# A change to a kernel

A Trainium2 kernel in raw Bass. Each change is traced through the code before it is run; then its result is given, and at the end why.

## The inputs

From the reference program:

~~~python
D_MODEL = 1024
BATCH = 1
SEQ = 256
DEPTH = 1
HA_HEADS = 8
HA_DK = 128
HA_DV = 128
CHUNK = 64
LRU_WIDTH = 1024
LRU_HEADS = 4
LRU_BLOCK = LRU_WIDTH // LRU_HEADS
CONV_WIDTH = 4
RG_C = 8.0
N_EXPERTS = 32
TOP_K = 4
D_FF = 1024
SWIGLU_LIMIT = 7.0
SWIGLU_ALPHA = 1.702
EPS = 1e-5
_IN_SIZES = (HA_HEADS * HA_DK, HA_HEADS * HA_DK, HA_HEADS * HA_DV, HA_HEADS * HA_DV,
             LRU_WIDTH, LRU_WIDTH, D_MODEL, D_MODEL)
IN_COLS = sum(_IN_SIZES)
kernel_name = "hgrn2_rglru_gated_merge_moe_block"
_drawn_inputs = setup_inputs
def setup_inputs(seed: int = 0) -> dict:
    key = jax.random.key(seed)
    ks = jax.random.split(key, 24)
    f32 = jnp.float32
    HK = HA_HEADS * HA_DK
    HV = HA_HEADS * HA_DV
    def nrm(k, shape, scale):
        return jax.random.normal(k, shape, f32) * scale
    a0 = jax.random.uniform(ks[11], (DEPTH, LRU_WIDTH), f32, 0.9, 0.999)
    s0 = a0 ** (1.0 / RG_C)
    lru_lambda = jnp.log(s0) - jnp.log1p(-s0)
    return {
        "x": nrm(ks[0], (BATCH, SEQ, D_MODEL), 1.0),
        "norm_mix": 1.0 + nrm(ks[1], (DEPTH, D_MODEL), 0.02),
        "w_in": nrm(ks[2], (DEPTH, D_MODEL, IN_COLS), D_MODEL ** -0.5),
        "lb_raw": nrm(ks[3], (DEPTH + 1, HK), 0.1),
        "gn_w": 1.0 + nrm(ks[4], (DEPTH, HV), 0.02),
        "conv_w": nrm(ks[5], (DEPTH, CONV_WIDTH, LRU_WIDTH), CONV_WIDTH ** -0.5),
        "conv_b": nrm(ks[6], (DEPTH, LRU_WIDTH), 0.01),
        "w_rg_a": nrm(ks[7], (DEPTH, LRU_HEADS, LRU_BLOCK, LRU_BLOCK), LRU_BLOCK ** -0.5),
        "b_rg_a": nrm(ks[8], (DEPTH, LRU_WIDTH), 0.01),
        "w_rg_x": nrm(ks[9], (DEPTH, LRU_HEADS, LRU_BLOCK, LRU_BLOCK), LRU_BLOCK ** -0.5),
        "b_rg_x": nrm(ks[10], (DEPTH, LRU_WIDTH), 0.01),
        "lru_lambda": lru_lambda,
        "w_proj_a": nrm(ks[12], (DEPTH, HV, D_MODEL), HV ** -0.5),
        "w_proj_b": nrm(ks[13], (DEPTH, LRU_WIDTH, D_MODEL), LRU_WIDTH ** -0.5),
        "w_out": nrm(ks[14], (DEPTH, D_MODEL, D_MODEL), D_MODEL ** -0.5),
        "norm_ffn": 1.0 + nrm(ks[15], (DEPTH, D_MODEL), 0.02),
        "w_router": nrm(ks[16], (DEPTH, D_MODEL, N_EXPERTS), D_MODEL ** -0.5),
        "b_router": nrm(ks[17], (DEPTH, N_EXPERTS), 0.01),
        "w_gu": nrm(ks[18], (DEPTH, N_EXPERTS, D_MODEL, 2 * D_FF), D_MODEL ** -0.5),
        "b_gu": nrm(ks[19], (DEPTH, N_EXPERTS, 2 * D_FF), 0.01),
        "w_down": nrm(ks[20], (DEPTH, N_EXPERTS, D_FF, D_MODEL), D_FF ** -0.5),
        "b_down": nrm(ks[21], (DEPTH, N_EXPERTS, D_MODEL), 0.01),
        "norm_final": 1.0 + nrm(ks[22], (D_MODEL,), 0.02),
    }
def setup_inputs(seed=0):
    import zlib
    import numpy as np
    out = dict(_drawn_inputs(seed))
    spreads = {}
    factors = {'lb_raw': 4.677,
     'gn_w': 2.864,
     'b_rg_a': 26.421,
     'b_rg_x': 22.068,
     'b_gu': 8.0,
     'b_down': 8.0,
     'norm_final': 7.979}
    for name, (base, spread) in spreads.items():
        noise = np.random.default_rng([zlib.crc32(name.encode()), seed]).standard_normal(out[name].shape)
        drawn = base * np.exp(spread * noise) if base else spread * noise
        out[name] = __import__('jax').numpy.asarray(drawn.astype(out[name].dtype))
    for name, factor in factors.items():
        out[name] = (out[name] * factor).astype(out[name].dtype)
    return out
~~~

## The kernel

This version passes the check below. Parts that the changes do not touch are left out, as marked.

~~~python
from contextlib import ExitStack
import numpy as np
import concourse.bass as bass
from concourse import mybir
P = 128
D = 1024
T = 256
TA = T // P
KC = D // P
HEADS = 8
CH = 64
NCH = T // CH
LH = 4
LB = 2
NE = 32
TOPK = 4
SLOTS = 64
PASSES = T // SLOTS
LIMIT = 7.0
ALPHA = 1.702
EPS = 1e-5
CONV = 4
RG_C = 8.0
RING = 12
TILE_F = 2048
E_TILES = 12
HG_TILES = 2 * HEADS
LRU_TILES = 3 * LH
MERGE_TILES = 2 * KC
OUT_TILES = 4
MIX_TILES = HG_TILES + LRU_TILES + MERGE_TILES + OUT_TILES
assert MIX_TILES % RING == 0 and E_TILES == RING
C_NMIX, C_NFFN, C_GN, C_CW, C_CB, C_BA, C_BX, C_LAM, C_LB0, C_LB1 = (8 * i for i in (0, 1, 2, 3, 7, 8, 9, 10, 11, 12))
N_VEC = 104
K_ID, K_MEAN, K_RESET, K_IOTA, K_TRI, K_ONE, K_WRAP, K_END = 0, 128, 256, 512, 640, 768, 896, 896 + NE + 1
ORDER = [("qf", h) if i == 0 else ("vg", h) for h in range(HEADS) for i in range(2)]
# ... lines 37 to 43 left out
TILE = {name: t for t, name in enumerate(ORDER)}
def build(nc, x, vecs, consts, causal, mixw, w_router, b_router, w_gu, b_gu, w_down, b_down, norm_final, out):
# ... lines 46 to 48 left out
    ALU = mybir.AluOpType
    ACT = mybir.ActivationFunctionType
    AX = mybir.AxisListType
    ctx = ExitStack()
    with ctx:
        def sb(name, shape, dt=f32):
            return ctx.enter_context(nc.sbuf_tensor(name, shape, dt))
        def sem(name):
            return ctx.enter_context(nc.semaphore(name))
        ring = sb("ring", [P, RING, TILE_F])
        cst = sb("cst", [P, K_END])
        causal_m = sb("causal_m", [P, P], i32)
# ... lines 61 to 64 left out
        reset_m = cst[:, K_RESET:K_RESET + T]
# ... lines 66 to 70 left out
        xn = sb("xn", [P, TA, D])
        hT = sb("hT", [P, KC, T])
        oA = sb("oA", [P, KC, T])
        oB = sb("oB", [P, KC, T])
        merged = sb("merged", [P, KC, T])
        ss = sb("ss", [P, 8])
        PSB = [ctx.enter_context(nc.psum_tensor(f"psb{i}", [P, 512], f32)) for i in range(8)]
        full = [sem(f"ring_full{i}") for i in range(RING)]
        tile_done = sem("tile_done")
        x_in = [sem(f"x_in{a}") for a in range(TA)]
        small_in = sem("small_in")
        causal_in = sem("causal_in")
        late_in = sem("late_in")
        out_done = sem("out_done")
        def slot_of(t):
            return t % RING
# ... lines 87 to 89 left out
        xn_ready = sem("xn_ready")
# ... lines 91 to 95 left out
        sigq_ready, sigf_ready, sigg_ready = sem("sigq_ready"), sem("sigf_ready"), sem("sigg_ready")
        qs_ready = sem("qs_ready")
        f_ready = sem("f_ready")
        lnf_ready = sem("lnf_ready")
        bcum_ready = sem("bcum_ready")
        exps_ready = sem("exps_ready")
        kq_ready = sem("kq_ready")
        v_ready = sem("v_ready")
        gs_ready = sem("gs_ready")
        st1_done = sem("st1_done")
        sc_ready = sem("sc_ready")
        st2_done = sem("st2_done")
        state_ready = sem("state_ready")
        o_done = sem("o_done")
        osq_ready = sem("osq_ready")
        o_copied = sem("o_copied")
        ms_done = sem("ms_done")
        r_ready = sem("r_ready")
        oA_ready = sem("oA_ready")
        xb_copied = sem("xb_copied")
        xc_ready = sem("xc_ready")
        rsig_ready = sem("rsig_ready")
        tanh_ready = sem("tanh_ready")
        w_ready = sem("w_ready")
        decay_ready = sem("decay_ready")
        mult_ready = sem("mult_ready")
        gsq_ready = sem("gsq_ready")
# ... lines 123 to 126 left out
        m_ready = sem("m_ready")
        x1_ready = sem("x1_ready")
        yo_done = sem("yo_done")
# ... lines 130 to 133 left out
        mask_ready = sem("mask_ready")
# ... lines 135 to 156 left out
        scr = {}
# ... lines 158 to 162 left out
        q_in, k_in, k_dec = sb("q_in", [P, T]), sb("k_in", [P, T]), sb("k_dec", [P, T])
        gs = [sb(f"gs{i}", [P, T]) for i in range(2)]
        o_sb = [sb(f"o_sb{i}", [P, T]) for i in range(2)]
        v_sb = [sb(f"v_sb{i}", [P, TA, P]) for i in range(2)]
        decs = [sb(f"decs{i}", [P, NCH]) for i in range(2)]
        kdT = sb("kdT", [P, TA, P])
        sc_sb = sb("sc_sb", [P, TA, P])
        S_sb = sb("S_sb", [P, NCH - 1, P])
        dv = sb("dv", [P, 96])
        LBV, OML, C8, NC8, Y8, T0, T1, T2, T3, T4 = (8 * i for i in range(10))
        xpad = sb("xpad", [P, LB, T + CONV - 1])
        xc = sb("xc", [P, LB, T])
        LR = [sb(f"lr{i}", [P, LB, T]) for i in range(8)]
        wr = sb("wr", [P, KC, NE])
        br = sb("br", [P, NE])
# ... lines 178 to 180 left out
        lg = sb("lg", [P, TA, NE])
# ... lines 182 to 202 left out
        ysb = LR[3][:, :, :].rearrange("p b n -> p (b n)")
        def v1(c):
            return vec[:, c:c + 1]
        def d1(c):
            return dv[:, c:c + 1]
# ... lines 208 to 218 left out
            def load_expert(it, e):
                for i in range(E_TILES):
                    sp.wait_ge(tile_done, it * E_TILES + (MIX_TILES - RING + i + 1))
                    src = (w_gu[e, i] if i < KC else
                           w_down[e, 2 * P * (i - KC):2 * P * (i - KC + 1), :].rearrange("(b p) n -> p b n", p=P))
                    dst = ring[:, i, :] if i < KC else ring[:, i, :].rearrange("p (b n) -> p b n", b=2)
                    sp.dma_start(dst, src).then_inc(full[i], 16)
# ... lines 226 to 238 left out
        def _(pool):
            pool.dma_start(causal_m[:, :], causal).then_inc(causal_in, 16)
            pool.dma_start(wr[:, :, :], w_router).then_inc(late_in, 16)
            pool.dma_start(br[:, :], b_router).then_inc(late_in, 16)
            pool.wait_ge(tile_done, MIX_TILES - OUT_TILES)
            pool.dma_start(ysb, b_down).then_inc(late_in, 16)
            pool.dma_start(nfin, norm_final).then_inc(late_in, 16)
            pool.dma_start(bgu, b_gu).then_inc(late_in, 16)
        @block.tensor
        def _(pe):
            def arrived(t):
                pe.wait_ge(full[slot_of(t)], 16 * (t // RING + 1))
            def wblk(t, b, k):
                o = b * D + k * P
                return ring[:, slot_of(t), o:o + P]
            def transposes(a, bank0):
                for kb in range(2):
                    for k4 in range(4):
                        k = 4 * kb + k4
                        last = nc.tensor.transpose(PSB[bank0 + kb][:, k4 * P:(k4 + 1) * P], xn[:, a, k * P:(k + 1) * P],
                                                   ident)
                    last.then_inc(xT_done, 1)
# ... lines 261 to 264 left out
            def proj_T(bank, col, t, b, rhs):
                for k in range(KC):
                    last = nc.tensor.matmul(PSB[bank][:, col:col + T], wblk(t, b, k), rhs[:, k, :],
                                            start=(k == 0), stop=(k == KC - 1))
                return last
# ... lines 270 to 343 left out
            def two_blocks(bank, t):
                arrived(t)
                proj_T(bank, 0, t, 0, hT)
                proj_T(bank, T, t, 1, hT).then_inc(tile_done, 1)
            for n in range(LH):
                bk, nbk = 4 * (n % 2), 4 * ((n + 1) % 2)
# ... lines 350 to 367 left out
                for g in range(2):
                    for j in range(LB):
                        for i in range(LB):
                            o = g * 512 + i * T + j * P
                            last = nc.tensor.matmul(PSB[bk + 2 + g][:, j * T:(j + 1) * T], ring[:, slot_of(t), o:o + P],
                                                    xc[:, i, :], start=(i == 0), stop=(i == LB - 1))
                last.then_inc(tile_done, 1)
                if n + 1 < LH:
                    if n >= 1:
                        pe.wait_ge(oB_ready, n)
                    two_blocks(nbk + 1, TILE["gate", n + 1])
            pe.wait_ge(oA_ready, HEADS)
            pe.wait_ge(oB_ready, LH - 1)
            for m in range(KC):
                t = TILE["mgate", m]
                bk = 2 * (m % 2)
                if m >= 2:
                    pe.wait_ge(m_ready, m - 1)
                two_blocks(bk, t)
                arrived(t + 1)
                proj_T(bk + 1, 0, t + 1, 0, oA)
                if m == 0:
                    pe.wait_ge(oB_ready, LH)
                proj_T(bk + 1, T, t + 1, 1, oB).then_inc(tile_done, 1)
            pe.wait_ge(m_ready, KC)
            for a in range(TA):
                for i in range(OUT_TILES):
                    t = TILE["out", i]
                    if a == 0:
                        arrived(t)
                    for k2 in range(2):
                        k = 2 * i + k2
                        for n2 in range(2):
                            o = k2 * D + n2 * 512
                            last = nc.tensor.matmul(PSB[2 * a + n2][:, :], merged[:, k, a * P:(a + 1) * P],
                                                    ring[:, slot_of(t), o:o + 512], start=(k == 0), stop=(k == KC - 1))
                    if a == 0 and i == OUT_TILES - 1:
                        last.then_inc(yo_done, 1)
                    elif a == TA - 1:
                        last.then_inc(tile_done, 1)
            pe.wait_ge(late_in, 80)
            for a in range(TA):
                pe.wait_ge(xn_ready, TA + a + 1)
                transposes(a, 4)
                pe.wait_ge(hT_ready, 2 * (TA + a + 1))
                if a == 1:
                    pe.wait_ge(mask_ready, 1)
                for k in range(KC):
                    last = nc.tensor.matmul(PSB[6][:, a * NE:(a + 1) * NE], hT[:, k, a * P:(a + 1) * P], wr[:, k, :],
                                            start=(k == 0), stop=(k == KC - 1))
                last.then_inc(lg_done, 1)
            pe.wait_ge(mask_ready, 2)
            nc.tensor.matmul(PSB[7][:, 0:NE], tri_m, mask[:, 0, :], start=True, stop=True)
            nc.tensor.matmul(PSB[7][:, NE:2 * NE], ones_m, mask[:, 0, :], start=True, stop=False)
            nc.tensor.matmul(PSB[7][:, NE:2 * NE], tri_m, mask[:, 1, :], start=False, stop=True)
            nc.tensor.matmul(PSB[7][:, 2 * NE:3 * NE], ones_m, mask[:, 0, :], start=True, stop=False)
            nc.tensor.matmul(PSB[7][:, 2 * NE:3 * NE], ones_m, mask[:, 1, :], start=False, stop=True).then_inc(rank_done, 1)
            def gather(it):
                pe.wait_ge(sel_ready, it + 1)
                for k in range(KC):
                    for a in range(TA):
                        last = nc.tensor.matmul(PSB[7][:, k * SLOTS:(k + 1) * SLOTS], xn[:, a, k * P:(k + 1) * P],
                                                sel[:, a, :], start=(a == 0), stop=(a == TA - 1))
                last.then_inc(gath_done, 1)
            def scatter(last_one=False):
                for a in range(TA):
                    for n2 in range(2):
                        r = n2 * SLOTS
                        last = nc.tensor.matmul(PSB[2 * a + n2][:, :], gT[r:r + SLOTS, a * P:(a + 1) * P],
                                                ysb[r:r + SLOTS, :], start=False, stop=False, skip_group_check=True)
                    if last_one:
                        last.then_inc(moe_done, 1)
                return last
# ... lines 441 to 500 left out
        def _(act):
            step = [0]
            def link(ins):
                step[0] += 1
                ins.then_inc(act_step, 1)
                act.wait_ge(act_step, step[0])
            def ln_exp_tables():
                nc.scalar.preload_act_table_set("natural_log_exp_and_others")
            def rstd(src, c, junk):
                link(nc.scalar.activation(junk, src, ACT.Square, accum_out=ss[:, c:c + 1]))
                link(nc.scalar.activation(ss[:, c:c + 1], ss[:, c:c + 1], ACT.Ln, scale=1.0 / D, bias=eps_t[:, :]))
                return nc.scalar.activation(ss[:, c:c + 1], ss[:, c:c + 1], ACT.Exp, scale=-0.5)
# ... lines 513 to 520 left out
            S = scr
# ... lines 522 to 567 left out
            XSQ, ARG, SIG, RS, IG, AD, TH, W = LR
            def copy_branch(n):
                act.wait_ge(tile_done, TILE["xb", n] + 1)
                if n >= 1:
                    act.wait_ge(xc_ready, n)
                nc.scalar.activation(xpad[:, :, CONV - 1:], PSB[4 * (n % 2)][:, :].rearrange("p (b n) -> p b n", b=LB),
                                     ACT.Copy).then_inc(xb_copied, 1)
            copy_branch(0)
            for n in range(LH):
                bk = 4 * (n % 2)
                act.wait_ge(tile_done, TILE["gate", n] + 1)
                if n >= 1:
                    act.wait_ge(oB_ready, n)
                nc.scalar.activation(XSQ[:, :, :], PSB[bk + 1][:, :].rearrange("p (b n) -> p b n", b=LB),
                                     ACT.Square).then_inc(gsq_ready, 1)
                if n + 1 < LH:
                    copy_branch(n + 1)
                act.wait_ge(tile_done, TILE["rg", n] + 1)
                for g, (dst, bc) in enumerate(((RS, C_BA), (IG, C_BX))):
                    for j in range(LB):
# ... lines 588 to 594 left out
                act.wait_ge(garg_ready, n + 1)
                nc.scalar.activation(SIG[:, :, :], ARG[:, :, :], ACT.Sigmoid, scale=1.5957691216057308).then_inc(gsig_ready, 1)
                ln_exp_tables()
                for j in range(LB):
                    last = nc.scalar.activation(AD[:, j, :], RS[:, j, :], ACT.Exp, scale=d1(C8 + LB * n + j))
                last.then_inc(decay_ready, 1)
                act.wait_ge(w_ready, n + 1)
                link(nc.scalar.activation(W[:, :, :], W[:, :, :], ACT.Ln))
                nc.scalar.activation(W[:, :, :], W[:, :, :], ACT.Exp, scale=0.5).then_inc(mult_ready, 1)
            for m in range(KC):
                act.wait_ge(tile_done, TILE["mgate", m] + 1)
                if m >= 2:
                    act.wait_ge(m_ready, m - 1)
                nc.scalar.activation(msig[m % 2], PSB[2 * (m % 2)][:, :], ACT.Sigmoid).then_inc(msig_ready, 1)
            ln_exp_tables()
            for a in range(TA):
                act.wait_ge(x1_ready, 2 * a + 2)
                rstd(xn[:, a, :], 2 + a, junk).then_inc(ssq_ready, 1)
            for a in range(TA):
                act.wait_ge(negmax_ready, a + 1)
                nc.scalar.activation(e4[:, a, 0:TOPK], top[:, a, 0:TOPK], ACT.Exp, bias=e4[:, a, 4:5],
                                     accum_out=e4[:, a, 5:6]).then_inc(e4_ready, 1)
            act.wait_ge(gT_done, 1)
            nc.scalar.activation(gT[:, :], PSB[6][:, 0:T], ACT.Copy).then_inc(gT_ready, 1)
            def expert(it):
                act.wait_ge(glu_ready, it + 1)
                act.wait_ge(act_ready, it + 1)
                nc.scalar.activation(sg[:, :], glu[:, :], ACT.Sigmoid, scale=ALPHA).then_inc(sig_ready, 1)
                act.wait_ge(gT_done, it + 2)
                nc.scalar.activation(gT[:, :], PSB[6][:, 0:T], ACT.Copy).then_inc(gT_ready, 1)
                act.wait_ge(tile_done, it * E_TILES + (MIX_TILES + E_TILES))
                nc.scalar.activation(ysb[:, :], PSB[6][:, :], ACT.Copy).then_inc(y_ready, 1)
            with act.Fori(0, NE) as e:
# ... lines 628 to 635 left out
            for a in range(TA):
                act.wait_ge(x2_ready, 2 * a + 2)
                rstd(x_t[:, a, :], 4 + a, xn[:, a, :]).then_inc(frs_ready, 1)
        @block.vector
        def _(dve):
            V = nc.vector
            chain = {"sem": dve_step, "n": 0}
            def link(ins):
                chain["n"] += 1
                ins.then_inc(chain["sem"], 1)
                dve.wait_ge(chain["sem"], chain["n"])
# ... lines 647 to 650 left out
            link(V.memset(ranks[:, :, PASSES * NE:], -1.0))
            V.memset(gates[:, :, PASSES * NE:], 0.0).then_inc(vec_ready, 1)
            dve.wait_ge(small_in, 32)
            lam = vec[:, C_LAM:C_LAM + 8]
            c8 = lambda c: dv[:, c:c + 8]
            link(V.tensor_scalar(c8(T0), lam, -1.0, None, ALU.mult))
            link(V.tensor_tensor(c8(Y8), lam, c8(T0), ALU.max))
            V.tensor_tensor(c8(LBV), vec[:, C_LB0:C_LB0 + 8], vec[:, C_LB1:C_LB1 + 8], ALU.subtract).then_inc(vec_ready, 1)
            def normed(src, c, a):
                dve.wait_ge(ssq_ready, c + a + 1)
                V.tensor_scalar(xn[:, a, :], src[:, a, :], ss[:, c + a:c + a + 1], None, ALU.mult).then_inc(xn_ready, 1)
            def fill_hT(a, bank0, c_norm, count):
                for kb in range(2):
                    dve.wait_ge(xT_done, count + kb + 1)
                    w = vec[:, c_norm + 4 * kb:c_norm + 4 * kb + 4].unsqueeze(2).to_broadcast([P, 4, P])
                    V.tensor_tensor(hT[:, 4 * kb:4 * kb + 4, a * P:(a + 1) * P],
                                    PSB[bank0 + kb][:, :].rearrange("p (k t) -> p k t", k=4), w, ALU.mult).then_inc(hT_ready, 1)
# ... lines 668 to 672 left out
            link(V.tensor_scalar(c8(LBV), c8(LBV), 1.0, None, ALU.add))
            link(V.reciprocal(c8(LBV), c8(LBV)))
            link(V.tensor_scalar(c8(OML), c8(LBV), -1.0, 1.0, ALU.mult, ALU.add))
            dve.wait_ge(causal_in, 16)
            S = scr
            for h in range(HEADS + 2):
                p, pp = h - 1, h - 2
# ... lines 680 to 683 left out
                    V.tensor_tensor(gs[p % 2][:, :], PSB[3][:, 0:T], S["sigg"][:, :], ALU.mult).then_inc(gs_ready, 1)
# ... lines 685 to 688 left out
                    V.tensor_tensor(S["qs"][:, :], PSB[0][:, 0:T], S["sigq"][:, :], ALU.mult).then_inc(qs_ready, 1)
# ... lines 690 to 696 left out
                if h < HEADS:
                    dve.wait_ge(sigf_ready, h + 1)
                    if h >= 1:
                        dve.wait_ge(lnf_ready, h)
                    V.tensor_scalar(S["f"][:, :], S["sigf"][:, :], d1(OML + h), d1(LBV + h), ALU.mult, ALU.add).then_inc(f_ready, 1)
                    dve.wait_ge(f_ready, h + 1)
                    V.tensor_scalar(S["k"][:, :], S["f"][:, :], -1.0, 1.0, ALU.mult, ALU.add)
                if 0 <= p < HEADS:
# ... lines 705 to 707 left out
                    V.scalar_tensor_tensor(S_sb[:, 2, :], S_sb[:, 1, :], decs[p % 2][:, 2:3], PSB[4][:, P:2 * P],
                                           ALU.mult, ALU.add).then_inc(state_ready, 1)
                if h < HEADS:
                    dve.wait_ge(lnf_ready, h + 1)
                    if h >= 1:
                        dve.wait_ge(exps_ready, h)
                    link(V.tensor_tensor_scan(S["bcum"][:, :], reset_m, S["lnf"][:, :], 0.0, ALU.mult, ALU.add))
                    b3 = S["bcum"][:, :].rearrange("p (n c) -> p n c", c=CH)
                    V.tensor_tensor(S["dlast"][:, :].rearrange("p (n c) -> p n c", c=CH),
                                    b3[:, :, CH - 1:CH].to_broadcast([P, NCH, CH]), b3, ALU.subtract).then_inc(bcum_ready, 1)
                if pp >= 0:
                    dve.wait_ge(r_ready, pp + 1)
                    link(V.tensor_tensor(o_sb[pp % 2][:, :], o_sb[pp % 2][:, :], S["rinv"][:, :], ALU.mult))
# ... lines 721 to 730 left out
                    V.tensor_copy(decs[h % 2][:, :], S["eb"][:, CH - 1::CH])
                    V.tensor_tensor(q_in[:, :], S["qs"][:, :], S["eb"][:, :], ALU.mult)
                    V.tensor_tensor(k_in[:, :], S["k"][:, :], S["enb"][:, :], ALU.mult)
                    V.tensor_tensor(k_dec[:, :], S["k"][:, :], S["edec"][:, :], ALU.mult).then_inc(kq_ready, 1)
            link(V.tensor_scalar(c8(T1), c8(Y8), 2.0, None, ALU.add))
            link(V.reciprocal(c8(T1), c8(T1)))
            link(V.tensor_tensor(c8(T1), c8(Y8), c8(T1), ALU.mult))
            link(V.tensor_tensor(c8(T2), c8(T1), c8(T1), ALU.mult))
            link(V.memset(c8(T3), 1.0 / 17))
            for m in (15, 13, 11, 9, 7, 5, 3, 1):
                link(V.tensor_tensor(c8(T3), c8(T3), c8(T2), ALU.mult))
                link(V.tensor_scalar(c8(T3), c8(T3), 1.0 / m, None, ALU.add))
            link(V.tensor_tensor(c8(T3), c8(T3), c8(T1), ALU.mult))
            link(V.tensor_scalar(c8(T0), c8(T0), 0.0, None, ALU.max))
            link(V.scalar_tensor_tensor(c8(T3), c8(T3), 2.0, c8(T0), ALU.mult, ALU.add))
            link(V.tensor_scalar(c8(NC8), c8(T3), RG_C, None, ALU.mult))
            V.tensor_scalar(c8(C8), c8(T3), -RG_C, None, ALU.mult).then_inc(vec_ready, 1)
            XSQ, ARG, SIG, RS, IG, AD, TH, W = LR
            for n in range(LH):
                bk = 4 * (n % 2)
                dve.wait_ge(xb_copied, n + 1)
                if n >= 1:
                    dve.wait_ge(tile_done, TILE["rg", n - 1] + 1)
                for k in range(CONV):
                    for b in range(LB):
                        c = LB * n + b
                        if k == 0:
                            last = V.tensor_scalar(xc[:, b, :], xpad[:, b, 0:T], v1(C_CW + c), v1(C_CB + c), ALU.mult, ALU.add)
                        else:
                            last = V.scalar_tensor_tensor(xc[:, b, :], xpad[:, b, k:k + T], v1(C_CW + 8 * k + c),
                                                          xc[:, b, :], ALU.mult, ALU.add)
                    if k < CONV - 1:
                        link(last)
                    else:
                        last.then_inc(xc_ready, 1)
                gate_ps = PSB[bk + 1][:, :].rearrange("p (b n) -> p b n", b=LB)
                dve.wait_ge(gsq_ready, n + 1)
                link(V.tensor_scalar(XSQ[:, :, :], XSQ[:, :, :], 0.044715, 1.0, ALU.mult, ALU.add))
                V.tensor_tensor(ARG[:, :, :], gate_ps, XSQ[:, :, :], ALU.mult).then_inc(garg_ready, 1)
                dve.wait_ge(tanh_ready, n + 1)
                link(V.tensor_scalar(W[:, :, :], TH[:, :, :], 1.0, None, ALU.add))
                link(V.reciprocal(W[:, :, :], W[:, :, :]))
                link(V.scalar_tensor_tensor(W[:, :, :], TH[:, :, :], 2.0, W[:, :, :], ALU.mult, ALU.mult))
                V.tensor_scalar(W[:, :, :], W[:, :, :], 2.0 ** -64, None, ALU.max).then_inc(w_ready, 1)
                dve.wait_ge(gsig_ready, n + 1)
                link(V.tensor_tensor(SIG[:, :, :], gate_ps, SIG[:, :, :], ALU.mult))
                dve.wait_ge(rsig_ready, n + 1)
                link(V.tensor_tensor(IG[:, :, :], xc[:, :, :], IG[:, :, :], ALU.mult))
                dve.wait_ge(mult_ready, n + 1)
                link(V.memset(W[:, :, 0:1], 1.0))
                link(V.tensor_tensor(IG[:, :, :], IG[:, :, :], W[:, :, :], ALU.mult))
# ... lines 782 to 784 left out
                link(last)
                V.tensor_tensor(oB[:, LB * n:LB * (n + 1), :], ARG[:, :, :], SIG[:, :, :], ALU.mult).then_inc(oB_ready, 1)
            for m in range(KC):
                dve.wait_ge(msig_ready, m + 1)
                dve.wait_ge(tile_done, TILE["mproj", m] + 1)
                s2 = msig[m % 2]
                link(V.tensor_tensor(s2, PSB[1 + 2 * (m % 2)][:, :], s2, ALU.mult))
                V.tensor_tensor(merged[:, m, :], s2[:, 0:T], s2[:, T:2 * T], ALU.add).then_inc(m_ready, 1)
            V.memset(gsel[:, :, :], 0.0)
            for a in range(TA):
                dve.wait_ge(*((yo_done, 1) if a == 0 else (tile_done, MIX_TILES)))
                for n2 in range(2):
                    c = slice(n2 * 512, (n2 + 1) * 512)
                    V.tensor_tensor(xn[:, a, c], PSB[2 * a + n2][:, :], x_t[:, a, c], ALU.add).then_inc(x1_ready, 1)
            dve.wait_ge(late_in, 80)
            iota_k = iota_m[:, 0:NE].unsqueeze(1).to_broadcast([P, TOPK, NE])
            def choose(a):
                dve.wait_ge(lg_done, a + 1)
                link(V.tensor_tensor(lg[:, a, :], PSB[6][:, a * NE:(a + 1) * NE], br[:, :], ALU.add))
                link(V.max(top[:, a, :], lg[:, a, :]))
                V.tensor_scalar(e4[:, a, 4:5], top[:, a, 0:1], -1.0, None, ALU.mult).then_inc(negmax_ready, 1)
                link(V.max_index(topi[:, a, :], top[:, a, :], lg[:, a, :]))
                link(V.tensor_copy(topf[:, a, :], topi[:, a, :]))
                link(V.tensor_tensor(oneh[:, :, :], iota_k, topf[:, a, 0:TOPK].unsqueeze(2).to_broadcast([P, TOPK, NE]),
                                     ALU.is_equal))
                V.tensor_reduce(mask[:, a, :], oneh[:, :, :].rearrange("p k e -> p e k"), AX.X, ALU.add).then_inc(mask_ready, 1)
                dve.wait_ge(e4_ready, a + 1)
                link(V.reciprocal(e4[:, a, 5:6], e4[:, a, 5:6]))
                link(V.tensor_tensor(oneh[:, :, :], oneh[:, :, :], e4[:, a, 0:TOPK].unsqueeze(2).to_broadcast([P, TOPK, NE]),
                                     ALU.mult))
                link(V.tensor_reduce(gate[:, a, :], oneh[:, :, :].rearrange("p k e -> p e k"), AX.X, ALU.add))
                link(V.tensor_scalar(gates[:, a, 0:NE], gate[:, a, :], e4[:, a, 5:6], None, ALU.mult))
                V.tensor_copy(gsel[:, a, :].rearrange("p (h e) -> p h e", h=2)[:, :, 0:NE],
                              gates[:, a, 0:NE].unsqueeze(1).to_broadcast([P, 2, NE])).then_inc(gated, 1)
            dve.wait_ge(x1_ready, 2)
            normed(xn, 2, 0)
            fill_hT(0, 4, C_NFFN, 4)
            dve.wait_ge(x1_ready, 4)
            normed(xn, 2, 1)
            choose(0)
            fill_hT(1, 4, C_NFFN, 6)
            choose(1)
            dve.wait_ge(gated, 2)
            V.tensor_copy(cmax[:, :], e4[:, 0, 5:6]).then_inc(gsel_ready, 1)
            dve.wait_ge(rank_done, 1)
# ... lines 830 to 834 left out
            STEPS = 2
            nffn_b = vec[:, C_NFFN:C_NFFN + KC].unsqueeze(2).to_broadcast([P, KC, SLOTS])
            def select(it):
                for a in range(TA):
                    last = V.tensor_scalar(sel[:, a, :], iota_m[:, 0:SLOTS], ranks[:, a, bass.ds(it, 1)], None, ALU.is_equal)
                last.then_inc(sel_ready, 1)
            def take_gathered():
                V.tensor_tensor(xs[:, :, :], PSB[7][:, :].rearrange("p (k s) -> p k s", k=KC), nffn_b,
                                ALU.mult).then_inc(xs_ready, 1)
            def expert(it, e):
                chain = [it * STEPS]
                def link(ins):
                    chain[0] = chain[0] + 1
                    ins.then_inc(moe_step, 1)
                    dve.wait_ge(moe_step, chain[0])
# ... lines 850 to 898 left out
def constants():
    c = np.zeros((P, K_END), np.float32)
    c[:, K_ID:K_ID + P] = np.eye(P)
    c[:, K_MEAN:K_MEAN + P] = 1.0 / P
    c[:, K_RESET:K_RESET + T] = np.arange(T) % CH != 0
    c[:, K_IOTA:K_IOTA + P] = np.arange(P) % SLOTS
    c[:, K_TRI:K_TRI + P] = np.triu(np.ones((P, P)), 1)
    c[:, K_ONE:K_ONE + P] = 1.0
    c[:NE, K_WRAP:K_WRAP + NE + 1] = np.eye(NE)[:, np.arange(NE + 1) % NE]
    j, i = np.arange(P)[:, None], np.arange(P)[None, :]
    causal = ((i >= j) & (i // CH == j // CH)).astype(np.int32)
    return c, causal
def kernel(**inputs):
# ... lines 912 to 914 left out
    def cols(v):
        return v.reshape(-1, P).T
    vecs = np.concatenate([cols(i[n]) for n in ("norm_mix", "norm_ffn", "gn_w", "conv_w", "conv_b", "b_rg_a", "b_rg_x",
                                                 "lru_lambda", "lb_raw")], axis=1)
    def block(w, c):
        return w[:, c * P:(c + 1) * P].reshape(KC, P, P).transpose(1, 0, 2).reshape(P, D)
# ... lines 921 to 947 left out
    arrays = {
# ... lines 949 to 951 left out
        "b_router": np.tile(i["b_router"], (P, 1)),
        "w_gu": w_gu, "b_gu": b_gu, "w_down": i["w_down"][0], "b_down": b_down,
        "norm_final": np.tile(i["norm_final"][None], (P, 1)),
# ... lines 955 to 957 left out
    args = [nc.dram_tensor(k, a.shape, mybir.dt.from_np(a.dtype), kind="ExternalInput").ap() for k, a in arrays.items()]
    args.append(nc.dram_tensor("out_y", (T, D), mybir.dt.float32, kind="ExternalOutput").ap())
# ... lines 960 to 963 left out
~~~

## The check

Each version is built for the chip and then run in the instruction-level simulator with its race detector on. The run must end, and the outputs must be finite and agree with the reference within bounds. A version can fail by a data race, a semaphore race, a deadlock, NaN or inf, wrong values, a read of memory that it has not written, or a refusal by the build. The simulator fills memory that was never written with NaN and refuses most reads of bytes that still belong to an earlier tile. The race detector takes semaphore waits and drains, with what follows from them, as order. Queue order serves between TensorE's matmuls and transposes, except in the row-tile case below; on another engine it does not order a compute instruction's write after an earlier compute instruction's read, whatever the distance. It also counts as data races, when nothing orders them, two engines on one PSUM bank and 32-partition quadrant, reads included; two matmuls from different row tiles of one tiling mode into one bank and quadrant; and two Pool instructions in which different Q7 cores both read or both write the same 16 partitions, the cores being counted from each operand's start partition. A wait on an engine's compute instruction covers its earlier compute instructions. Most reads of SBUF or PSUM bytes last written under another tensor's name are refused, padding included.

## Change 1, to the kernel above

~~~diff
--- before.py
+++ after.py
@@ -116,6 +116,7 @@
         xc_ready = sem("xc_ready")
         rsig_ready = sem("rsig_ready")
         tanh_ready = sem("tanh_ready")
+        th_ready, lns_ready = sem("th_ready"), sem("lns_ready")
         w_ready = sem("w_ready")
         decay_ready = sem("decay_ready")
         mult_ready = sem("mult_ready")
@@ -171,7 +172,7 @@
         dv = sb("dv", [P, 96])
         LBV, OML, C8, NC8, Y8, T0, T1, T2, T3, T4 = (8 * i for i in range(10))
         xpad = sb("xpad", [P, LB, T + CONV - 1])
-        xc = sb("xc", [P, LB, T])
+        xc = [sb(f"xc{i}", [P, LB, T]) for i in range(2)]
         LR = [sb(f"lr{i}", [P, LB, T]) for i in range(8)]
         wr = sb("wr", [P, KC, NE])
         br = sb("br", [P, NE])
@@ -370,7 +371,7 @@
                         for i in range(LB):
                             o = g * 512 + i * T + j * P
                             last = nc.tensor.matmul(PSB[bk + 2 + g][:, j * T:(j + 1) * T], ring[:, slot_of(t), o:o + P],
-                                                    xc[:, i, :], start=(i == 0), stop=(i == LB - 1))
+                                                    xc[n % 2][:, i, :], start=(i == 0), stop=(i == LB - 1))
                 last.then_inc(tile_done, 1)
                 if n + 1 < LH:
                     if n >= 1:
@@ -389,33 +390,37 @@
                 if m == 0:
                     pe.wait_ge(oB_ready, LH)
                 proj_T(bk + 1, T, t + 1, 1, oB).then_inc(tile_done, 1)
-            pe.wait_ge(m_ready, KC)
-            for a in range(TA):
-                for i in range(OUT_TILES):
-                    t = TILE["out", i]
-                    if a == 0:
-                        arrived(t)
-                    for k2 in range(2):
-                        k = 2 * i + k2
-                        for n2 in range(2):
-                            o = k2 * D + n2 * 512
-                            last = nc.tensor.matmul(PSB[2 * a + n2][:, :], merged[:, k, a * P:(a + 1) * P],
-                                                    ring[:, slot_of(t), o:o + 512], start=(k == 0), stop=(k == KC - 1))
-                    if a == 0 and i == OUT_TILES - 1:
-                        last.then_inc(yo_done, 1)
-                    elif a == TA - 1:
-                        last.then_inc(tile_done, 1)
-            pe.wait_ge(late_in, 80)
-            for a in range(TA):
-                pe.wait_ge(xn_ready, TA + a + 1)
-                transposes(a, 4)
+            def project_out(a, i):
+                t = TILE["out", i]
+                for k2 in range(2):
+                    k = 2 * i + k2
+                    for n2 in range(2):
+                        o = k2 * D + n2 * 512
+                        last = nc.tensor.matmul(PSB[2 * a + n2][:, :], merged[:, k, a * P:(a + 1) * P],
+                                                ring[:, slot_of(t), o:o + 512], start=(k == 0), stop=(k == KC - 1))
+                return last
+            def logits(a):
                 pe.wait_ge(hT_ready, 2 * (TA + a + 1))
-                if a == 1:
-                    pe.wait_ge(mask_ready, 1)
                 for k in range(KC):
-                    last = nc.tensor.matmul(PSB[6][:, a * NE:(a + 1) * NE], hT[:, k, a * P:(a + 1) * P], wr[:, k, :],
+                    last = nc.tensor.matmul(PSB[6 + a][:, 0:NE], hT[:, k, a * P:(a + 1) * P], wr[:, k, :],
                                             start=(k == 0), stop=(k == KC - 1))
                 last.then_inc(lg_done, 1)
+            pe.wait_ge(m_ready, KC)
+            for i in range(OUT_TILES):
+                arrived(TILE["out", i])
+                last = project_out(0, i)
+            last.then_inc(yo_done, 1)
+            pe.wait_ge(late_in, 80)
+            project_out(1, 0).then_inc(tile_done, 1)
+            project_out(1, 1).then_inc(tile_done, 1)
+            pe.wait_ge(xn_ready, TA + 1)
+            transposes(0, 4)
+            project_out(1, 2).then_inc(tile_done, 1)
+            logits(0)
+            project_out(1, 3).then_inc(tile_done, 1)
+            pe.wait_ge(xn_ready, TA + 2)
+            transposes(1, 4)
+            logits(1)
             pe.wait_ge(mask_ready, 2)
             nc.tensor.matmul(PSB[7][:, 0:NE], tri_m, mask[:, 0, :], start=True, stop=True)
             nc.tensor.matmul(PSB[7][:, NE:2 * NE], ones_m, mask[:, 0, :], start=True, stop=False)
@@ -598,8 +603,10 @@
                 for j in range(LB):
                     last = nc.scalar.activation(AD[:, j, :], RS[:, j, :], ACT.Exp, scale=d1(C8 + LB * n + j))
                 last.then_inc(decay_ready, 1)
+                act.wait_ge(th_ready, n + 1)
+                nc.scalar.activation(W[:, :, :], TH[:, :, :], ACT.Ln, bias=1.0)
+                nc.scalar.activation(TH[:, :, :], TH[:, :, :], ACT.Ln, scale=2.0).then_inc(lns_ready, 1)
                 act.wait_ge(w_ready, n + 1)
-                link(nc.scalar.activation(W[:, :, :], W[:, :, :], ACT.Ln))
                 nc.scalar.activation(W[:, :, :], W[:, :, :], ACT.Exp, scale=0.5).then_inc(mult_ready, 1)
             for m in range(KC):
                 act.wait_ge(tile_done, TILE["mgate", m] + 1)
@@ -673,65 +680,6 @@
             link(V.tensor_scalar(c8(LBV), c8(LBV), 1.0, None, ALU.add))
             link(V.reciprocal(c8(LBV), c8(LBV)))
             link(V.tensor_scalar(c8(OML), c8(LBV), -1.0, 1.0, ALU.mult, ALU.add))
-            dve.wait_ge(causal_in, 16)
-            S = scr
-            for h in range(HEADS + 2):
-                p, pp = h - 1, h - 2
-                if 0 <= p < HEADS:
-                    dve.wait_ge(sigg_ready, p + 1)
-                    if p >= 2:
-                        dve.wait_ge(oA_ready, p - 1)
-                    V.tensor_tensor(gs[p % 2][:, :], PSB[3][:, 0:T], S["sigg"][:, :], ALU.mult).then_inc(gs_ready, 1)
-                if h < HEADS:
-                    dve.wait_ge(sigq_ready, h + 1)
-                    if h >= 1:
-                        dve.wait_ge(kq_ready, h)
-                    V.tensor_tensor(S["qs"][:, :], PSB[0][:, 0:T], S["sigq"][:, :], ALU.mult).then_inc(qs_ready, 1)
-                if 0 <= p < HEADS:
-                    dve.wait_ge(st1_done, p + 1)
-                    if p >= 1:
-                        dve.wait_ge(o_done, p)
-                    for a in range(TA):
-                        V.copy_predicated(sc_sb[:, a, :], causal_m[:, :], PSB[4][:, a * P:(a + 1) * P])
-                    V.tensor_copy(kdT[:, :, :], PSB[5][:, 0:T].rearrange("p (a n) -> p a n", a=TA)).then_inc(sc_ready, 1)
-                if h < HEADS:
-                    dve.wait_ge(sigf_ready, h + 1)
-                    if h >= 1:
-                        dve.wait_ge(lnf_ready, h)
-                    V.tensor_scalar(S["f"][:, :], S["sigf"][:, :], d1(OML + h), d1(LBV + h), ALU.mult, ALU.add).then_inc(f_ready, 1)
-                    dve.wait_ge(f_ready, h + 1)
-                    V.tensor_scalar(S["k"][:, :], S["f"][:, :], -1.0, 1.0, ALU.mult, ALU.add)
-                if 0 <= p < HEADS:
-                    dve.wait_ge(st2_done, p + 1)
-                    link(V.tensor_copy(S_sb[:, 0, :], PSB[4][:, 0:P]))
-                    link(V.scalar_tensor_tensor(S_sb[:, 1, :], S_sb[:, 0, :], decs[p % 2][:, 1:2], PSB[5][:, 0:P], ALU.mult, ALU.add))
-                    V.scalar_tensor_tensor(S_sb[:, 2, :], S_sb[:, 1, :], decs[p % 2][:, 2:3], PSB[4][:, P:2 * P],
-                                           ALU.mult, ALU.add).then_inc(state_ready, 1)
-                if h < HEADS:
-                    dve.wait_ge(lnf_ready, h + 1)
-                    if h >= 1:
-                        dve.wait_ge(exps_ready, h)
-                    link(V.tensor_tensor_scan(S["bcum"][:, :], reset_m, S["lnf"][:, :], 0.0, ALU.mult, ALU.add))
-                    b3 = S["bcum"][:, :].rearrange("p (n c) -> p n c", c=CH)
-                    V.tensor_tensor(S["dlast"][:, :].rearrange("p (n c) -> p n c", c=CH),
-                                    b3[:, :, CH - 1:CH].to_broadcast([P, NCH, CH]), b3, ALU.subtract).then_inc(bcum_ready, 1)
-                if pp >= 0:
-                    dve.wait_ge(r_ready, pp + 1)
-                    link(V.tensor_tensor(o_sb[pp % 2][:, :], o_sb[pp % 2][:, :], S["rinv"][:, :], ALU.mult))
-                    V.scalar_tensor_tensor(oA[:, pp, :], o_sb[pp % 2][:, :], v1(C_GN + pp), gs[pp % 2][:, :],
-                                           ALU.mult, ALU.mult).then_inc(oA_ready, 1)
-                if h < HEADS:
-                    dve.wait_ge(exps_ready, h + 1)
-                if 0 <= p < HEADS:
-                    dve.wait_ge(o_done, p + 1)
-                    if p >= 2:
-                        dve.wait_ge(oA_ready, p - 1)
-                    V.tensor_copy(o_sb[p % 2][:, :], PSB[7][:, 0:T]).then_inc(o_copied, 1)
-                if h < HEADS:
-                    V.tensor_copy(decs[h % 2][:, :], S["eb"][:, CH - 1::CH])
-                    V.tensor_tensor(q_in[:, :], S["qs"][:, :], S["eb"][:, :], ALU.mult)
-                    V.tensor_tensor(k_in[:, :], S["k"][:, :], S["enb"][:, :], ALU.mult)
-                    V.tensor_tensor(k_dec[:, :], S["k"][:, :], S["edec"][:, :], ALU.mult).then_inc(kq_ready, 1)
             link(V.tensor_scalar(c8(T1), c8(Y8), 2.0, None, ALU.add))
             link(V.reciprocal(c8(T1), c8(T1)))
             link(V.tensor_tensor(c8(T1), c8(Y8), c8(T1), ALU.mult))
@@ -745,37 +693,100 @@
             link(V.scalar_tensor_tensor(c8(T3), c8(T3), 2.0, c8(T0), ALU.mult, ALU.add))
             link(V.tensor_scalar(c8(NC8), c8(T3), RG_C, None, ALU.mult))
             V.tensor_scalar(c8(C8), c8(T3), -RG_C, None, ALU.mult).then_inc(vec_ready, 1)
+            dve.wait_ge(causal_in, 16)
+            S = scr
+            for h in range(HEADS + 2):
+                p, pp = h - 1, h - 2
+                if 0 <= p < HEADS:
+                    dve.wait_ge(sigg_ready, p + 1)
+                    if p >= 2:
+                        dve.wait_ge(oA_ready, p - 1)
+                    V.tensor_tensor(gs[p % 2][:, :], PSB[3][:, 0:T], S["sigg"][:, :], ALU.mult).then_inc(gs_ready, 1)
+                if h < HEADS:
+                    dve.wait_ge(sigq_ready, h + 1)
+                    if h >= 1:
+                        dve.wait_ge(kq_ready, h)
+                    V.tensor_tensor(S["qs"][:, :], PSB[0][:, 0:T], S["sigq"][:, :], ALU.mult).then_inc(qs_ready, 1)
+                if 0 <= p < HEADS:
+                    dve.wait_ge(st1_done, p + 1)
+                    if p >= 1:
+                        dve.wait_ge(o_done, p)
+                    for a in range(TA):
+                        V.copy_predicated(sc_sb[:, a, :], causal_m[:, :], PSB[4][:, a * P:(a + 1) * P])
+                    V.tensor_copy(kdT[:, :, :], PSB[5][:, 0:T].rearrange("p (a n) -> p a n", a=TA)).then_inc(sc_ready, 1)
+                if h < HEADS:
+                    dve.wait_ge(sigf_ready, h + 1)
+                    if h >= 1:
+                        dve.wait_ge(lnf_ready, h)
+                    V.tensor_scalar(S["f"][:, :], S["sigf"][:, :], d1(OML + h), d1(LBV + h), ALU.mult, ALU.add).then_inc(f_ready, 1)
+                    dve.wait_ge(f_ready, h + 1)
+                    V.tensor_scalar(S["k"][:, :], S["f"][:, :], -1.0, 1.0, ALU.mult, ALU.add)
+                if 0 <= p < HEADS:
+                    dve.wait_ge(st2_done, p + 1)
+                    link(V.tensor_copy(S_sb[:, 0, :], PSB[4][:, 0:P]))
+                    link(V.scalar_tensor_tensor(S_sb[:, 1, :], S_sb[:, 0, :], decs[p % 2][:, 1:2], PSB[5][:, 0:P], ALU.mult, ALU.add))
+                    V.scalar_tensor_tensor(S_sb[:, 2, :], S_sb[:, 1, :], decs[p % 2][:, 2:3], PSB[4][:, P:2 * P],
+                                           ALU.mult, ALU.add).then_inc(state_ready, 1)
+                if h < HEADS:
+                    dve.wait_ge(lnf_ready, h + 1)
+                    if h >= 1:
+                        dve.wait_ge(exps_ready, h)
+                    link(V.tensor_tensor_scan(S["bcum"][:, :], reset_m, S["lnf"][:, :], 0.0, ALU.mult, ALU.add))
+                    b3 = S["bcum"][:, :].rearrange("p (n c) -> p n c", c=CH)
+                    V.tensor_tensor(S["dlast"][:, :].rearrange("p (n c) -> p n c", c=CH),
+                                    b3[:, :, CH - 1:CH].to_broadcast([P, NCH, CH]), b3, ALU.subtract).then_inc(bcum_ready, 1)
+                if pp >= 0:
+                    dve.wait_ge(r_ready, pp + 1)
+                    link(V.tensor_tensor(o_sb[pp % 2][:, :], o_sb[pp % 2][:, :], S["rinv"][:, :], ALU.mult))
+                    V.scalar_tensor_tensor(oA[:, pp, :], o_sb[pp % 2][:, :], v1(C_GN + pp), gs[pp % 2][:, :],
+                                           ALU.mult, ALU.mult).then_inc(oA_ready, 1)
+                if h < HEADS:
+                    dve.wait_ge(exps_ready, h + 1)
+                if 0 <= p < HEADS:
+                    dve.wait_ge(o_done, p + 1)
+                    if p >= 2:
+                        dve.wait_ge(oA_ready, p - 1)
+                    V.tensor_copy(o_sb[p % 2][:, :], PSB[7][:, 0:T]).then_inc(o_copied, 1)
+                if h < HEADS:
+                    V.tensor_copy(decs[h % 2][:, :], S["eb"][:, CH - 1::CH])
+                    V.tensor_tensor(q_in[:, :], S["qs"][:, :], S["eb"][:, :], ALU.mult)
+                    V.tensor_tensor(k_in[:, :], S["k"][:, :], S["enb"][:, :], ALU.mult)
+                    V.tensor_tensor(k_dec[:, :], S["k"][:, :], S["edec"][:, :], ALU.mult).then_inc(kq_ready, 1)
             XSQ, ARG, SIG, RS, IG, AD, TH, W = LR
-            for n in range(LH):
-                bk = 4 * (n % 2)
+            def convolve(n):
+                x_c = xc[n % 2]
                 dve.wait_ge(xb_copied, n + 1)
-                if n >= 1:
-                    dve.wait_ge(tile_done, TILE["rg", n - 1] + 1)
+                if n >= 2:
+                    dve.wait_ge(tile_done, TILE["rg", n - 2] + 1)
                 for k in range(CONV):
                     for b in range(LB):
                         c = LB * n + b
                         if k == 0:
-                            last = V.tensor_scalar(xc[:, b, :], xpad[:, b, 0:T], v1(C_CW + c), v1(C_CB + c), ALU.mult, ALU.add)
+                            last = V.tensor_scalar(x_c[:, b, :], xpad[:, b, 0:T], v1(C_CW + c), v1(C_CB + c), ALU.mult, ALU.add)
                         else:
-                            last = V.scalar_tensor_tensor(xc[:, b, :], xpad[:, b, k:k + T], v1(C_CW + 8 * k + c),
-                                                          xc[:, b, :], ALU.mult, ALU.add)
+                            last = V.scalar_tensor_tensor(x_c[:, b, :], xpad[:, b, k:k + T], v1(C_CW + 8 * k + c),
+                                                          x_c[:, b, :], ALU.mult, ALU.add)
                     if k < CONV - 1:
                         link(last)
                     else:
                         last.then_inc(xc_ready, 1)
+            convolve(0)
+            for n in range(LH):
+                bk = 4 * (n % 2)
                 gate_ps = PSB[bk + 1][:, :].rearrange("p (b n) -> p b n", b=LB)
                 dve.wait_ge(gsq_ready, n + 1)
                 link(V.tensor_scalar(XSQ[:, :, :], XSQ[:, :, :], 0.044715, 1.0, ALU.mult, ALU.add))
                 V.tensor_tensor(ARG[:, :, :], gate_ps, XSQ[:, :, :], ALU.mult).then_inc(garg_ready, 1)
+                if n + 1 < LH:
+                    convolve(n + 1)
                 dve.wait_ge(tanh_ready, n + 1)
-                link(V.tensor_scalar(W[:, :, :], TH[:, :, :], 1.0, None, ALU.add))
-                link(V.reciprocal(W[:, :, :], W[:, :, :]))
-                link(V.scalar_tensor_tensor(W[:, :, :], TH[:, :, :], 2.0, W[:, :, :], ALU.mult, ALU.mult))
-                V.tensor_scalar(W[:, :, :], W[:, :, :], 2.0 ** -64, None, ALU.max).then_inc(w_ready, 1)
+                V.tensor_scalar(TH[:, :, :], TH[:, :, :], 2.0 ** -64, None, ALU.max).then_inc(th_ready, 1)
                 dve.wait_ge(gsig_ready, n + 1)
                 link(V.tensor_tensor(SIG[:, :, :], gate_ps, SIG[:, :, :], ALU.mult))
                 dve.wait_ge(rsig_ready, n + 1)
-                link(V.tensor_tensor(IG[:, :, :], xc[:, :, :], IG[:, :, :], ALU.mult))
+                link(V.tensor_tensor(IG[:, :, :], xc[n % 2][:, :, :], IG[:, :, :], ALU.mult))
+                dve.wait_ge(lns_ready, n + 1)
+                V.tensor_tensor(W[:, :, :], TH[:, :, :], W[:, :, :], ALU.subtract).then_inc(w_ready, 1)
                 dve.wait_ge(mult_ready, n + 1)
                 link(V.memset(W[:, :, 0:1], 1.0))
                 link(V.tensor_tensor(IG[:, :, :], IG[:, :, :], W[:, :, :], ALU.mult))
@@ -791,16 +802,17 @@
                 link(V.tensor_tensor(s2, PSB[1 + 2 * (m % 2)][:, :], s2, ALU.mult))
                 V.tensor_tensor(merged[:, m, :], s2[:, 0:T], s2[:, T:2 * T], ALU.add).then_inc(m_ready, 1)
             V.memset(gsel[:, :, :], 0.0)
-            for a in range(TA):
+            def residual(a):
                 dve.wait_ge(*((yo_done, 1) if a == 0 else (tile_done, MIX_TILES)))
                 for n2 in range(2):
                     c = slice(n2 * 512, (n2 + 1) * 512)
                     V.tensor_tensor(xn[:, a, c], PSB[2 * a + n2][:, :], x_t[:, a, c], ALU.add).then_inc(x1_ready, 1)
+                dve.wait_ge(x1_ready, 2 * a + 2)
             dve.wait_ge(late_in, 80)
             iota_k = iota_m[:, 0:NE].unsqueeze(1).to_broadcast([P, TOPK, NE])
             def choose(a):
                 dve.wait_ge(lg_done, a + 1)
-                link(V.tensor_tensor(lg[:, a, :], PSB[6][:, a * NE:(a + 1) * NE], br[:, :], ALU.add))
+                link(V.tensor_tensor(lg[:, a, :], PSB[6 + a][:, 0:NE], br[:, :], ALU.add))
                 link(V.max(top[:, a, :], lg[:, a, :]))
                 V.tensor_scalar(e4[:, a, 4:5], top[:, a, 0:1], -1.0, None, ALU.mult).then_inc(negmax_ready, 1)
                 link(V.max_index(topi[:, a, :], top[:, a, :], lg[:, a, :]))
@@ -816,14 +828,11 @@
                 link(V.tensor_scalar(gates[:, a, 0:NE], gate[:, a, :], e4[:, a, 5:6], None, ALU.mult))
                 V.tensor_copy(gsel[:, a, :].rearrange("p (h e) -> p h e", h=2)[:, :, 0:NE],
                               gates[:, a, 0:NE].unsqueeze(1).to_broadcast([P, 2, NE])).then_inc(gated, 1)
-            dve.wait_ge(x1_ready, 2)
-            normed(xn, 2, 0)
-            fill_hT(0, 4, C_NFFN, 4)
-            dve.wait_ge(x1_ready, 4)
-            normed(xn, 2, 1)
-            choose(0)
-            fill_hT(1, 4, C_NFFN, 6)
-            choose(1)
+            for a in range(TA):
+                residual(a)
+                normed(xn, 2, a)
+                fill_hT(a, 4, C_NFFN, 4 + 2 * a)
+                choose(a)
             dve.wait_ge(gated, 2)
             V.tensor_copy(cmax[:, :], e4[:, 0, 5:6]).then_inc(gsel_ready, 1)
             dve.wait_ge(rank_done, 1)
~~~

### Trace

**Step 1. The diff by hunk.**
- Two semaphores are added, `th_ready` and `lns_ready`.
- `xc` becomes two buffers of [P, 2, 256] fp32, 2 KiB per partition more; the recurrence-gate matmuls read `xc[n % 2]`.
- PE's tail is rewritten with `project_out` and `logits`. Second-half projection tiles are interleaved with transposes, and logits move from columns of `PSB[6]` to `PSB[6 + a]`.
- ACT gets two Ln activations: TH to W, then TH in place. The `link`ed Ln on W goes.
- DVE's T1..T3, NC8, C8 arithmetic moves ahead of the head loop.
- `convolve(n)` is split out and run one block ahead. W's four-operation chain becomes a floor on TH and a subtract after `lns_ready`.
- `residual`, `normed`, `fill_hT` and `choose` run completely for a = 0, then for a = 1. `choose` reads `PSB[6 + a]`.

**Step 2. The doubled `xc`.** `convolve(0)` writes buffer 0 and `convolve(1)` buffer 1. `convolve(2)` rewrites buffer 0 after `dve.wait_ge(tile_done, TILE["rg", 0] + 1)`, which covers PE's reads. DVE's own read of buffer 0 was `link(V.tensor_tensor(IG..., xc[n % 2]...))` at n = 0, closed by its link. `convolve(3)` waits likewise on rg 1. Any aliases of `xc` would be in left-out lines; nothing is assumed of them.

**Step 3. Can the look-ahead stall?** `convolve(1)` in trip 0 waits for `xb_copied` 2. ACT issues `copy_branch(1)` after Square 0 and before its wait on rg 0, and that copy needs `xc_ready` 1, which `convolve(0)` gave. In trip 2, `convolve(3)` needs `xb_copied` 4 and rg 1, both before ACT's wait on rg 2. The printed waits form no cycle. PE's lines 350 to 367 are left out.

**Step 4. The W and TH handshake.** DVE waits for `tanh_ready` n+1, floors TH and raises `th_ready`. ACT waits for it and then issues:
`nc.scalar.activation(W[:, :, :], TH[:, :, :], ACT.Ln, bias=1.0)`
`nc.scalar.activation(TH[:, :, :], TH[:, :, :], ACT.Ln, scale=2.0).then_inc(lns_ready, 1)`

DVE waits for `lns_ready`, which covers both, subtracts into W and raises `w_ready`; ACT then takes the Exp in place on W. Values: W held 2·TH/(1+TH), and Ln(2·TH) − Ln(1+TH) is its logarithm; the floor 2^-64 keeps Ln's argument positive. W's users in block n−1 are closed by ACT's wait `oB_ready` n at Square.

**Step 5. What orders the two Ln activations between themselves?** The first reads all 512 fp32 of TH in each partition. The second writes the same 512. No `link`, no semaphore wait and no drain stands between them; the preceding wait, `th_ready`, was met before either issued, and `lns_ready` is raised only by the second. Both sit on the ACT queue, which the Trainium skill's page on PSUM calls strict FIFO. That is issue order, and the check states that on an engine other than TensorE queue order does not order a write after an earlier read, whatever the distance. The second activation's in-place read belongs to the same instruction as its write and is no trouble, but the first activation's read of TH is unordered with that write. The kernel elsewhere waits on its own engine for exactly this: DVE waits for `kq_ready` h before rewriting `S["qs"]`, whose reader was also DVE. So a write-after-read race on TH arises at n = 0 and again in each of the four blocks.

**Step 6. The moved softplus arithmetic.** T1 reads Y8, which ACT transforms in left-out lines; LBV's arithmetic just before stands after the same unseen waits. Each moved operation but the last, C8's, is linked, and C8 is raised on `vec_ready` earlier than before. The printed lines show no fault; the unseen ACT threshold is not guessed.

**Step 7. Banks in PE's new tail.** `project_out(1, ·)` writes banks 2 and 3 while `residual(0)` reads 0 and 1. `transposes` write 4 and 5; for a = 1 they follow `xn_ready` 4, raised by DVE after `fill_hT(0)`. `logits(0)` uses bank 6. `logits(1)` uses bank 7, read by DVE in `choose(1)` with a link; the rank matmuls into bank 7 wait for `mask_ready` 2, later than that read. `tile_done` still rises once for each of the four output tiles.

**Step 8. Does the one-half-at-a-time DVE order progress?**
- `residual(0)` raises `x1_ready` to 2.
- ACT passes `act.wait_ge(x1_ready, 2 * a + 2)` for a = 0, does `rstd` and raises `ssq_ready` to 3.
- DVE's `normed(xn, 2, 0)` passes; PE transposes; `fill_hT(0, 4, C_NFFN, 4)` takes `xT_done` 5 and 6; PE raises `lg_done` to 1.
- `choose(0)` raises `negmax_ready` and `mask_ready`, then waits at `dve.wait_ge(e4_ready, a + 1)`, needing 1.
- ACT's e4 loop comes after the whole `rstd` loop, which the diff leaves alone. ACT is at a = 1, waiting for `x1_ready` 4.
- Only `residual(1)` lifts `x1_ready` from 2 to 4, and it comes after `choose(0)` on DVE.

So DVE waits for ACT and ACT for DVE. PE stops too, at `xn_ready` 4. The old order did both residuals before `choose(0)`. This second fault is certain as well, provided the run reaches it.

**Step 9. Weighing.** Two faults stand on printed lines. The TH race is in every block of the recurrent branch, starting with block 0. The deadlock lies in the router phase, after the mixer's output projection. Neither depends on timing: no wait separates the two activations on any schedule, and the cycle of waits closes on any schedule. The TH access is met much earlier, so the forecast is that the race detector reports TH first. The remaining doubt is whether the stopped run would be reported ahead of it.

Verdict before the run: it fails with a data race (chance of passing: 2 in 100).

### Result

The version deadlocked.

~~~text
DeadlockException: Deadlock detected!
simulate(): machine quiescent with 56 timeline(s) still parked — deadlock:
  core 0 I-1475: parked on SemWait { wait: SyncWait { sync_type: semaphore, id: 122, ant_name: Some("xn_ready"), wait_mode: sem_ge_imm, wait_value: Some(4), wait_reg: None }, receive_overhead_ns: 29 }
  core 0 I-2159: parked on SemWait { wait: SyncWait { sync_type: semaphore, id: 164, ant_name: Some("x1_ready"), wait_mode: sem_ge_imm, wait_value: Some(4), wait_reg: None }, receive_overhead_ns: 8 }
~~~

## Trying a fix

Step 8: PE stands at `xn_ready` 4 and ACT at `x1_ready` 4, behind its e4 loop's late start; merging the two ACT loops keeps DVE's new order. Step 5's TH race also stands on printed lines; `link` on the first Ln closes it.

~~~diff
--- before.py
+++ after.py
@@ -605,5 +605,5 @@
                 last.then_inc(decay_ready, 1)
                 act.wait_ge(th_ready, n + 1)
-                nc.scalar.activation(W[:, :, :], TH[:, :, :], ACT.Ln, bias=1.0)
+                link(nc.scalar.activation(W[:, :, :], TH[:, :, :], ACT.Ln, bias=1.0))
                 nc.scalar.activation(TH[:, :, :], TH[:, :, :], ACT.Ln, scale=2.0).then_inc(lns_ready, 1)
                 act.wait_ge(w_ready, n + 1)
@@ -618,5 +618,4 @@
                 act.wait_ge(x1_ready, 2 * a + 2)
                 rstd(xn[:, a, :], 2 + a, junk).then_inc(ssq_ready, 1)
-            for a in range(TA):
                 act.wait_ge(negmax_ready, a + 1)
                 nc.scalar.activation(e4[:, a, 0:TOPK], top[:, a, 0:TOPK], ACT.Exp, bias=e4[:, a, 4:5],
~~~

ACT now raises `e4_ready` to 1 before asking for `x1_ready` 4, so `choose(0)` ends and `residual(1)` runs. The link orders TH's overwrite after its read and restores the old one link per block, so `act_step` totals match. The risks are an alias of `junk`, now written after `choose(0)`, and the unseen waits around the moved softplus arithmetic. Both seem small, so a pass is likely. Chance of passing: 86 in 100.

The patched version passed the check.

The pass confirms that the merged loop breaks the cycle. The version was not run on a chip. The `link` was never tested alone: "Step 5's TH race also stands on printed lines" is a reading that neither printed run bears out, as the first message names a deadlock alone. The check's rule as stated asks for an order between the first Ln's read of TH and the second's overwrite. No other printed loop pair needs mending.

## Why change 1 failed

A wait must be met by an increment that is not queued behind it, directly or through a wait on another queue. The rule follows from the code's counts. Before the change DVE did both residuals ahead of `choose(0)`, which protected the same two ACT loops. A chip would hang too, since the Trainium skill's page on debugging hangs lists unsatisfiable semaphore waits as a cause.

The trace in hindsight. Step 8 found the cycle exactly. Step 9 went wrong by ranking step 5's race above it. Step 5 applied the stated rule on a write after an earlier read; it was step 9 that turned this into a forecast of the message.

The deadlocked run had passed all four recurrent blocks and its message names no race, but whether races are reported before a stopped run is not shown. The patched version has the `link`, so its pass cannot test the pair without it. Step 5's claim therefore stays unconfirmed, and whether a chip orders the pair is not settled by these runs.

The printed code alone made the deadlock certain through explicit wait counts. The forecast of a race report needed more: that the detector flags this pair, and that it does so ahead of the stop.

To carry over. When one engine's two-half work is regrouped half by half, check that every engine which answers it within a half gives that answer before any wait that only the next half can lift. Where a cycle proved by wait counts and a race both stand on printed lines, mend both, and do not take the earlier place in the program as proof that the detector flags the race.
